# A change to a kernel

A Trainium2 kernel in raw Bass. Each change is traced through the code before it is run; then its result is given, and at the end why.

## The inputs

From the reference program:

~~~python
D_MODEL = 1024
BATCH = 1
SEQ = 512
DEPTH = 2
N_MIXERS = 2
N_HGRN_LAYERS = (DEPTH + 1) // 2
N_ATTN_LAYERS = DEPTH // 2
HGRN_EXPAND = 128
HGRN_HEADS = D_MODEL // HGRN_EXPAND
HGRN_KEY_DIM = HGRN_EXPAND
HGRN_VAL_DIM = D_MODEL // HGRN_HEADS
HGRN_QK_WIDTH = HGRN_HEADS * HGRN_KEY_DIM
HGRN_V_WIDTH = HGRN_HEADS * HGRN_VAL_DIM
HGRN_IN_WIDTH = 2 * HGRN_QK_WIDTH + 2 * HGRN_V_WIDTH
HGRN_CHUNK = 64
ATTN_HEAD_DIM = 128
DILATED_GROUPS = ((128, 1), (512, 4), (2048, 16))
HEADS_PER_GROUP = 4
N_GROUPS = len(DILATED_GROUPS)
ATTN_HEADS = HEADS_PER_GROUP * N_GROUPS
ATTN_WIDTH = ATTN_HEADS * ATTN_HEAD_DIM
ROPE_THETA = 10000.0
D_FF = ((8 * D_MODEL // 3 + 255) // 256) * 256
NORM_EPS = 1e-6
DEPTH_2 = 1
D_RNN = D_MODEL
RG_HEADS = 4
RG_BLOCK = D_RNN // RG_HEADS
RG_C = 8.0
CONV4_WIDTH = 4
D_CONV = D_MODEL
CONV3_WIDTH = 3
D_FF_2 = ((8 * D_MODEL + 3 * 256 - 1) // (3 * 256)) * 256
PLE_DIM = 256
EPS = 1e-6
W_IN = sum(IN_SPLITS)
_drawn_inputs = setup_inputs
def setup_inputs(seed=0):
    out = dict(first_inputs(seed))
    for name, value in second_inputs(seed + 1).items():
        if name != "x":
            out[name + "_2"] = value
    return out
def setup_inputs(seed=0):
    import zlib
    import numpy as np
    out = dict(_drawn_inputs(seed))
    spreads = {}
    factors = {'hgrn_out_norm': 3.08,
     'b_rg_r_2': 61.482,
     'b_rg_i_2': 32.893,
     'g_ple_2': 7.301,
     'norm_ffn': 3.586,
     'attn_w_qkv': 3.229,
     'attn_w_out': 3.226}
    for name, (base, spread) in spreads.items():
        noise = np.random.default_rng([zlib.crc32(name.encode()), seed]).standard_normal(out[name].shape)
        drawn = base * np.exp(spread * noise) if base else spread * noise
        out[name] = __import__('jax').numpy.asarray(drawn.astype(out[name].dtype))
    for name, factor in factors.items():
        out[name] = (out[name] * factor).astype(out[name].dtype)
    return out
~~~

## The kernel

This version passes the check below. Parts that the changes do not touch are left out, as marked.

~~~python
from contextlib import ExitStack
import itertools
import numpy as np
import concourse.bass as bass
from concourse import mybir
F32 = mybir.dt.float32
F32R = mybir.dt.float32r
U8 = mybir.dt.uint8
ALU = mybir.AluOpType
ACT = mybir.ActivationFunctionType
AX_X = mybir.AxisListType.X
P = 128
S = 512
# ... lines 14 to 17 left out
TT = S // P
HG = 8
AH = 12
GH = 4
# ... lines 22 to 25 left out
CUT = 32
# ... lines 27 to 71 left out
PAN = panel_plan()
# ... lines 73 to 91 left out
class Chain:
    def __init__(self, eng, sem):
        self.eng, self.sem, self.base, self.k, self.i, self.per = eng, sem, 0, 0, None, 0
    def now(self):
        return self.base + self.k if self.i is None else self.per * self.i + (self.base + self.k)
    def step(self, ins):
        ins.then_inc(self.sem, 1)
        self.k += 1
    def settle(self):
        self.eng.wait_ge(self.sem, self.now())
    def link(self, ins):
        self.step(ins)
        self.settle()
# ... lines 105 to 114 left out
def build(nc, wall, x_t, p_t, vecs_d, ident_d, cs_d, lmask_d, amask_d, sel_d, out_t):
    with ExitStack() as ctx:
        UNIT = 4 * S
        def sb(name, shape, dt=F32):
            return ctx.enter_context(nc.sbuf_tensor(name, shape, dt))
        def sem(name):
            return ctx.enter_context(nc.semaphore(name))
# ... lines 122 to 132 left out
        rstd = sb("rstd", [P, S])
        rcol = sb("rcol", [P, 2 * TT])
        ones_r = sb("ones_r", [P, P], F32R)
        ones = ones_r[:].bitcast(F32)
        ident = sb("ident", [P, P])
# ... lines 138 to 142 left out
        amask = sb("amask", [P, 4, P])
        region["sel"] = (nc.sbuf_base + 31) // 32 * 32
        sel = sb("sel", [P, GH, P])
        mst = sb("mst", [P, AH, TT])
# ... lines 147 to 154 left out
        def place(name, where, unit, shape, dt=F32):
            return nc.alloc_sbuf_tensor_at(name, shape, dt, offset=region[where] + int(unit * UNIT))
# ... lines 157 to 176 left out
        aqk = place("aqk", "a", 0, [P, 2 * AH, S])
        av = place("av", "a", 24, [P, 3, TT, S])
        o_raw = place("o_raw", "a", 0, [P, AH, S])
        ao_hi = place("ao_hi", "a", 12, [P, AH, S], F32R)
        ao_lo = place("ao_lo", "a", 24, [P, AH, S], F32R)
# ... lines 182 to 187 stand in the diff
        erow = place("erow", "a", 12, [GH, 3, S])
        fac = place("fac", "a", 36, [P, 3, S], F32R)
        trow = place("trow", "a", 39, [GH, S])
        x4 = place("x4", "a", 0, [P, KC, S])
        x4_hi = place("x4_hi", "a", 8, [P, KC, S], F32R)
# ... lines 193 to 203 left out
        sum_hi = [place(f"sum_hi{a}", where, 0, [P, S], F32R) for a, where in enumerate(("sq", "un"))]
        sum_lo = [place(f"sum_lo{a}", where, 1, [P, S], F32R) for a, where in enumerate(("sq", "un"))]
        p_hi = place("p_hi", "ssq2", 0, [P, 2, S], F32R)
        p_lo = place("p_lo", "un", 0, [P, 2, S], F32R)
        PB = [ctx.enter_context(nc.psum_tensor(f"bank{i}", [P, S], F32)) for i in range(8)]
        MS = PB[4]
# ... lines 210 to 223 left out
        group_free = sem("group_free")
# ... lines 225 to 236 left out
        columns_scaled = sem("columns_scaled")
# ... lines 238 to 281 left out
        rot_ready = sem("rot_ready")
        v_ready = sem("v_ready")
        qk_ready = sem("qk_ready")
        s_done = sem("s_done")
        max_ready = sem("max_ready")
# ... lines 287 to 292 stand in the diff
        sums_ready = sem("sums_ready")
        lrows_done = sem("lrows_done")
        lrow_ready = sem("lrow_ready")
        row_diff = sem("row_diff")
        row_exp = sem("row_exp")
        fac_made = sem("fac_made")
# ... lines 299 to 333 left out
        def wait_apart(eng, s, value):
            eng.wait_ge(s, value)
            eng.sem_inc(waits_apart, 1)
# ... lines 337 to 379 left out
        def score_bank(hd):
            return PB[5] if hd < GH else PB[5 + hd % 2]
        def turn_bank(hd):
            return PB[7] if hd < GH or hd % 2 == 0 else MS
        def weigh_bank(hd):
            return PB[7] if hd < GH else PB[(4, 5, 6, 7, 2, 3, 2, 3)[hd - GH]]
        def factor_bank(hd):
            return PB[(5, 6, 7, 4)[hd % 4]]
        def scores_of(hd):
            return s_ab[0 if hd < GH else hd % 2]
        def turned_scores(hd):
# ... lines 391 to 405 stand in the diff
            return (PB[6], PB[7]) if (g, t) == (0, 2) else (PB[0], PB[1]) if (g, t) == (0, 3) else pair(GRP[f"a{g}"] + t)
        def rg_banks(q):
            return [PB[n] for n in ((4, 5), (6, 7), (0, 1), (2, 3))[q]]
        def tokens(t):
            return slice(t * S // 2, (t + 1) * S // 2)
        def part_bank(t, c):
            return PB[5 + c] if t else pair(GRP["gate"] + 3)[c]
        def sum_bank(t):
            return PB[7] if t else MS
        def ple_banks(q):
            return (PB[5], PB[6]) if q == 2 else pair(GRP["ple"] + q)
        def rx_banks(t):
            return [PB[n] for n in ((0, 1), (2, 3), (6, 7), (4, 5))[t]]
        block = ctx.enter_context(nc.Block())
        @block.sync
        def _(sp):
            def load_panels(a, b):
                n = (b - a) // 2
                with sp.Fori(0, n) as i:
                    for s in range(2):
                        sp.wait_ge(lo_ready, i * 2 + (a + s - 1))
                        sp.dma_start(raw[:, (a + s) % 2, :], wall[i * 2 + (a + s)]).then_inc(raw_loaded[(a + s) % 2], 16)
                if (b - a) % 2:
                    sp.wait_ge(lo_ready, b - 2)
                    sp.dma_start(raw[:, (b - 1) % 2, :], wall[b - 1]).then_inc(raw_loaded[(b - 1) % 2], 16)
# ... lines 431 to 436 left out
            sp.dma_start(h[:, 0, :], x_v[:, 0, :]).then_inc(x0_loaded, 16)
            first_weights(0)
            sp.dma_start(h[:, 1, :], x_v[:, 1, :]).then_inc(x_loaded[0], 16)
            first_weights(1)
            for j in range(1, KC // 2):
                sp.dma_start(h[:, 2 * j:2 * j + 2, :], x_v[:, 2 * j:2 * j + 2, :]).then_inc(x_loaded[j], 16)
                first_weights(j + 1)
            for n in range(2, 4):
                sp.dma_start(raw[:, n % 2, :], wall[MIX[n]]).then_inc(raw_loaded[n % 2], 16)
            sp.dma_start(ident[:], ident_d).then_inc(const_loaded, 16)
            sp.dma_start(amask[:], amask_d).then_inc(const_loaded, 16)
            sp.dma_start(lmask_f[:], lmask_d).then_inc(const_loaded, 16)
            sp.wait_ge(consts_ready, 2)
            for a in (0, FAC_LO):
                sp.dma_start(sel[a:a + GH, :, :], sel_d).then_inc(const_loaded, 16)
            for n in range(4, HOUT):
                sp.wait_ge(lo_ready, n - 1)
                sp.dma_start(raw[:, n % 2, :], wall[MIX[n]]).then_inc(raw_loaded[n % 2], 16)
# ... lines 455 to 461 stand in the diff
            for p in range(PAN["ple"], PAN["end"]):
                at = PAN["end"] - 1 if p == PAN["ple"] else p - 1
                sp.wait_ge(lo_ready, p - 1)
                sp.dma_start(raw[:, p % 2, :], wall[at]).then_inc(raw_loaded[p % 2], 16)
            out_v = out_t.rearrange("(k p) s -> p k s", p=P)
            stores = ((0, 0, 2), (0, 2, 4), (0, 6, 8), (0, 4, 6), (1, 0, 2), (1, 2, 4), (1, 6, 8), (1, 4, 6))
            for t, a, b in stores:
                if a < OUT_SPLIT:
                    sp.wait_ge(out_ready, OUT_SPLIT * t + b)
                else:
                    sp.wait_ge(out_ready_pool, (KC - OUT_SPLIT) * (t + 1))
                sp.dma_start(out_v[:, a:b, tokens(t)], h[:, a:b, tokens(t)]).then_inc(out_stored, 16)
            sp.wait_ge(out_stored, 16 * len(stores))
        @block.gpsimd
        def _(pool):
# ... lines 477 to 500 left out
            def out_pieces(p, a, b):
# ... lines 502 to 508 left out
                if b == 4:
                    pool.wait_ge(out_lo, 4 * (p - HOUT) + 4)
                    pool.sem_inc(lo_ready, 1)
# ... lines 512 to 528 left out
            for n, (a, b) in enumerate(FIRST_PIECES):
                for p in range(2):
                    pool.wait_ge(first_hi, 2 * n + p + 1)
                    c = slice(a * HALF, b * HALF)
                    nc.gpsimd.tensor_tensor(first_wlo[p][:, c], first_raw[p][:, c], first_whi[p][:, c].bitcast(F32),
                                            ALU.subtract).then_inc(first_lo, 1)
            pool.wait_ge(first_lo, 2 * len(FIRST_PIECES))
            pool.sem_inc(lo_ready, 2)
# ... lines 537 to 566 left out
            for t in range(2):
# ... lines 568 to 570 left out
                for j in range(OUT_SPLIT, KC):
                    x = h[:, j, tokens(t)]
                    nc.gpsimd.tensor_tensor(x, x, rstd[:, tokens(t)], ALU.mult).then_inc(out_ready_pool, 1)
        @block.scalar
        def _(act):
            ch = Chain(act, act_chain)
            def af(out, in_, func, **k):
                return nc.scalar.activation(out, in_, func, **k)
            def conv(p, i=None, step=2):
# ... lines 580 to 584 left out
                else:
                    act.wait_ge(raw_loaded[s], i * (8 * step) + 16 * (p // 2))
                    act.wait_ge(panel_done, i * step + (p - 1))
                af(w_hi[:, s, :], raw[:, s, :], ACT.Copy).then_inc(hi_ready, 1)
# ... lines 589 to 600 left out
            def upper(m, j):
# ... lines 602 to 608 left out
                af(u_hi[:, j, :], h[:, j, :], ACT.Copy, scale=gain_of(m, j)).then_inc(uhi_ready, 1)
            def upper_sums(m):
                for a in range(2 if m == TWIN else 1):
                    act.wait_ge(sum_added, SQ0[m] + (2 * KC - 1 + a if m == TWIN else KC))
                    af(sum_hi[a][:], (ssq2 if a else ssq)[:], ACT.Copy).then_inc(sum_upper, 1)
            def norm_scale(m):
                act.wait_ge(ms_ready, m + 1)
                if m == TWIN:
                    ch.link(af(rstd2[:], MS[:], ACT.Ln, bias=eps[:, 0:1], scale=1.0 / DM))
                    af(rstd2[:], rstd2[:], ACT.Exp, scale=-0.5).then_inc(r4_ready, 1)
                    act.wait_ge(t5_ready, 1)
                    ch.link(af(rstd[:], sq[:, 0, :], ACT.Ln, bias=eps[:, 0:1], scale=1.0 / DM))
                    af(rstd[:], rstd[:], ACT.Exp, scale=-0.5).then_inc(r5_ready, 1)
                    return
                ch.step(af(rstd[:], MS[:], ACT.Ln, bias=eps[:, 0:1], scale=1.0 / DM))
                if m == 0:
                    ch.step(af(rcol[:, 0:TT], PB[5][:, 0:TT], ACT.Ln, bias=eps[:, 0:1], scale=1.0 / DM))
                ch.settle()
                af(rstd[:], rstd[:], ACT.Exp, scale=-0.5).then_inc(rstd_ready, 1)
                if m == 0:
# ... lines 629 to 638 stand in the diff
                        conv(p0 + per * q + t + 2)
                    if ahead and q < 2:
                        conv(p0 + per * (q + 1) + 1)
                    for j in (2 * q, 2 * q + 1):
                        upper(m, j)
# ... lines 644 to 680 left out
            act.sem_inc(hi_ready, 2)
# ... lines 682 to 701 left out
            def by_tokens(p0, g, n_th, col, tile):
                conv(p0 + 2)
                for t in range(TT):
# ... lines 705 to 709 left out
                    if t % 2:
                        ins.then_inc(group_free, 1)
# ... lines 712 to 742 left out
            def head_upper(hd):
                act.wait_ge(o_made, hd - (HG - 2) + 1)
                af(o_hi[:, hd, :], root_bank(hd)[:], ACT.Copy).then_inc(ohi_made, 1)
# ... lines 746 to 772 left out
            head_upper(HG - 2)
            head_upper(HG - 1)
            residual(PAN["hgrn_out"], 1, 1, ahead=True)
            ffn(0, 1)
            def exps(hd):
# ... lines 778 to 784 stand in the diff
                        ins = af(s_ab[1][:, n, :], s_ab[1][:, n, :], ACT.Exp, bias=cols[:, r + 1, n:n + 1],
                                 scale=ATT_SCALE, accum_out=cols[:, r + 3, n:n + 1])
                ins.then_inc(p_ready, 1)
            def turned(hd):
                act.wait_ge(pt_done, hd + 1)
                if hd < GH:
                    af(pt_b[:, 1:TT, :], MS[:, P:S].rearrange("p (n c) -> p n c", c=P), ACT.Copy)
                af(turned_scores(hd), turn_bank(hd)[:].rearrange("p (n c) -> p n c", c=P), ACT.Copy)\
                    .then_inc(pt_ready, 1)
            def halves(g, t):
                for c in range(2):
                    bank = qk_banks(g, t)[c]
                    act.wait_ge(qk_ready, 4 * g + t)
                    af(rot[0:64, c, :], bank[64:128, :], ACT.Copy)
                    af(rot[64:128, c, :], bank[0:64, :], ACT.Copy).then_inc(rot_ready, 1)
            def values(g, c):
                if c < TT - 1:
                    act.wait_ge(tok_done, (TT - 1) * (2 + g) + c + 1)
                else:
                    act.wait_ge(panel_done, (PAN["a0"] + 4, PAN["v1"], PAN["v2"])[g] + 2)
                k = (TT if g else 0) + c
# ... lines 806 to 819 stand in the diff
                af(ao_hi[:, hd, :], factor_bank(hd)[:], ACT.Copy).then_inc(aohi_ready, 1)
            for t in range(4):
                act.wait_ge(panel_done, PAN["a0"] + t + 1)
                if t == 0:
                    conv(PAN["a0"] + t + 2)
                    norm_scale(2)
                halves(0, t)
                if t:
                    conv(PAN["a0"] + t + 2)
                if t == 3:
                    column_scale()
            conv(PAN["a0"] + 6)
            for c in range(TT):
                values(0, c)
            conv(PAN["a0"] + 7)
            for g in (1, 2):
                for t in range(4):
                    p, hd = PAN[f"a{g}"] + t, 4 * (g - 1) + t
                    act.wait_ge(panel_done, p + 1)
                    if hd:
                        turned(hd - 1)
                    halves(g, t)
                    conv(p + 2)
                    exps(hd)
            conv(PAN["v1"] + 2)
            turned(7)
# ... lines 846 to 854 stand in the diff
            exps(10)
# ... lines 856 to 863 stand in the diff
            act.wait_ge(fac_zeroed, 1)
            for g in range(3):
                act.wait_ge(fac_made, g + 1)
                af(fac[0:GH, g, :], erow[:, g, :], ACT.Copy).then_inc(fac_upper, 1)
            values(2, 0)
# ... lines 869 to 888 left out
            for t in range(4):
# ... lines 890 to 896 left out
                for j in (2 * t, 2 * t + 1):
                    act.wait_ge(x4_made, j + 1)
                    af(x4_hi[:, j, :], x4[:, j, :], ACT.Copy).then_inc(x4_upper, 1)
# ... lines 900 to 902 left out
            act.wait_ge(group_free, GRP["rg"] + 2)
            for s in range(2):
                for q in range(4):
# ... lines 906 to 917 left out
                    if s == 0:
                        ins.then_inc(group_free, 1)
                    else:
                        act.wait_ge(ig_ready, 2 * q + 2)
                        act.sem_inc(group_free, 1)
# ... lines 923 to 944 left out
            for j in range(KC):
# ... lines 946 to 954 left out
                af(m_hi[:, j, :], un[:, s, :], ACT.Copy, scale=0.5).then_inc(mhi_ready, 1)
            residual(PAN["rg_out"], 1, 5)
            ffn(2, 5)
            for q in range(4):
# ... lines 959 to 962 left out
                for c in range(2):
                    ins = af(side[:, 2 * q + c, :], ple_banks(q)[c][:], ACT.Copy)
                    if q == 0 and c == 0:
                        act.wait_ge(group_free, GRP["ple"] + 2)
                ins.then_inc(group_free, 1)
# ... lines 968 to 990 left out
            def last_factor(t):
                af(sum_bank(t)[:, tokens(t)], rstd[:, tokens(t)], ACT.Exp, scale=-0.5).then_inc(rstd_ready, 1)
            def last_factor_out(t):
                act.wait_ge(rstd_ready, 8 + t)
                af(rstd[:, tokens(t)], rstd[:, tokens(t)], ACT.Exp, scale=-0.5).then_inc(rstd_out, 1)
# ... lines 996 to 1014 left out
        def _(dve):
            ch = Chain(dve, dve_chain)
            tt, ts, stt = nc.vector.tensor_tensor, nc.vector.tensor_scalar, nc.vector.scalar_tensor_tensor
            cp = nc.vector.tensor_copy
            def lower(m, j):
                dve.wait_ge(uhi_ready, KC * m + j + 1)
                stt(u_lo[:, j, :], h[:, j, :], vec(GAIN[m] + (KC if m == TWIN else 0), j), u_hi[:, j, :].bitcast(F32),
                    ALU.mult, ALU.subtract).then_inc(u_ready, 1)
# ... lines 1023 to 1033 left out
            def residual(p0, g0, per, r, m):
                for q in range(4):
                    dve.wait_ge(panel_done, p0 + per * (q + 1))
                    for c in range(2):
                        j = 2 * q + c
                        tt(h[:, j, :], h[:, j, :], pair(g0 + q)[c][:], ALU.add).then_inc(h_ready, 1)
                    dve.wait_ge(h_ready, KC * r + 2 * q + 2)
                    dve.sem_inc(group_free, 1)
# ... lines 1042 to 1051 left out
            def scaled_pair(g, tiles, ready, before):
                for c in range(2):
                    tt(tiles[c], pair(g)[c][:], rstd[:], ALU.mult).then_inc(ready, 1)
                dve.wait_ge(ready, before + 2)
                dve.sem_inc(group_free, 1)
            def ffn(f, r, m):
                dve.wait_ge(rstd_ready, m + 1)
                with dve.Fori(0, FT // 2) as i:
                    ch.enter(i, 4)
                    for s in range(2):
                        g = GRP[f"up{f}"] + s
                        dve.wait_ge(panel_done, i * 2 + (PAN[f"up{f}"] + s + 1))
                        tt(sq[:, s, :], pair(g)[0][:], rstd[:], ALU.mult).then_inc(sgin_ready, 1)
                        tt(un[:, s, :], pair(g)[1][:], rstd[:], ALU.mult).then_inc(group_free, 1)
                        dve.wait_ge(group_free, i * 2 + (g + 3))
# ... lines 1067 to 1069 left out
                        tt(act_lo[:, i * 2 + s, :], un[:, s, :], act_hi[:, i * 2 + s, :].bitcast(F32),
                           ALU.subtract).then_inc(act_ready, 1)
                ch.leave(FT // 2)
                if f == 2:
                    dve.wait_ge(p_loaded, 16)
                    ch.link(cp(p_hi[:], un[:]))
                    tt(p_lo[:], un[:], p_hi[:].bitcast(F32), ALU.subtract).then_inc(pf_ready, 1)
                residual(PAN[f"down{f}"], GRP[f"down{f}"], 3, r, m + 1)
            dve.wait_ge(vecs_loaded, 16)
            def first_sums(j):
                total = PB[6][:]
                dve.wait_ge(sq_ready, j + 1)
                if j == 1:
                    tt(total, first_sq[:, 0, :], first_sq[:, 1, :], ALU.add).then_inc(sum_added, 2)
                elif j:
                    dve.wait_ge(sum_added, j)
                    tt(total if j < KC - 1 else ssq[:], total, first_sq[:, j, :], ALU.add).then_inc(sum_added, 1)
# ... lines 1087 to 1111 left out
            def both_scaled(n, t, ready, before):
# ... lines 1113 to 1116 left out
                dve.sem_inc(group_free, 1)
# ... lines 1118 to 1129 left out
            def keys(p):
# ... lines 1131 to 1133 left out
                ts(key[p % 2][:], forget[:], -1.0, 1.0, ALU.mult, ALU.add).then_inc(key_ready, 1)
# ... lines 1135 to 1155 left out
            def take_products(p, a):
                n = 2 * STEPS * p + a
                dve.wait_ge(lev_done, n + 1)
                bank = PB[5 + a][:].rearrange("p (n c) -> p n c", c=P)
                s3 = scores[(2 * p + a) % 4][:].rearrange("p (n c) -> p n c", c=P)
                own = lmask[:, len(LEVELS):len(LEVELS) + 1, :].to_broadcast([P, TT, P])
                nc.vector.copy_predicated(s3, own, bank).then_inc(lev_free, 1)
            def take_level(p, l):
# ... lines 1164 to 1166 left out
                bank = level_bank(l)[:].rearrange("p (a n c) -> p a n c", a=2 * TT, c=span_of(l))
                nc.vector.copy_predicated(later_half(scores_of_pair[p % 2][:], l), level_mask(l), bank)\
                    .then_inc(lev_free, 2)
            def chunk_states(hd):
                bank, to = tail_bank(hd), states_of(hd)
# ... lines 1172 to 1188 left out
            def head_normed(hd):
# ... lines 1190 to 1194 left out
                tt(o_lo[:, hd, :], out, o_hi[:, hd, :].bitcast(F32), ALU.subtract).then_inc(oh_ready, 1)
# ... lines 1196 to 1200 left out
            def last_lower(hd):
                dve.wait_ge(ohi_made, hd - (HG - 2) + 1)
                tt(o_lo[:, hd, :], root_bank(hd)[:], o_hi[:, hd, :].bitcast(F32), ALU.subtract).then_inc(oh_ready, 1)
# ... lines 1204 to 1228 left out
            cp(lmask[:], lmask_f[:]).then_inc(masks_ready, 1)
# ... lines 1230 to 1233 left out
            cp(sel_r[:], sel[:]).then_inc(sel_ready, 1)
# ... lines 1235 to 1274 left out
            def rotate(g, t):
                for c in range(2):
                    j = (t // 2) * AH + GH * g + 2 * (t % 2) + c
                    dve.wait_ge(rot_ready, 2 * (4 * g + t) + c + 1)
                    bank = qk_banks(g, t)[c][:]
                    ch.step(tt(bank, bank, cs[:, 0, :], ALU.mult))
                    ch.link(tt(rot[:, c, :], rot[:, c, :], cs[:, 1, :], ALU.mult))
                    if g:
                        ins = tt(by_tile(aqk[:, j, :]), by_four(bank), by_four(rot[:, c, :]), ALU.add)
                    else:
                        ins = tt(aqk[:, j, :], bank, rot[:, c, :], ALU.add)
                ins.then_inc(qk_ready, 1)
                dve.wait_ge(qk_ready, 4 * g + t + 1)
                dve.sem_inc(group_free, 1)
            def spread(k, n=TT):
# ... lines 1290 to 1304 stand in the diff
                ch.settle()
                ts(cols[:, r + 1, :], mst[:, hd, :], -ATT_SCALE, None, ALU.mult).then_inc(max_ready, 1)
            def head_sums(hd):
                r = 4 * (hd % 2)
                dve.wait_ge(p_ready, hd + 1)
                if hd < GH:
# ... lines 1311 to 1320 stand in the diff
                ins = tt(cs[:, a, :], cs[:, a, :], rstd[:], ALU.mult)
            ch.link(ins)
            for t in range(4):
                rotate(0, t)
            for g in (1, 2):
                for t in range(4):
# ... lines 1327 to 1329 left out
                        head_sums(hd - 1)
                    maxima(hd)
                    if 0 < hd <= GH:
                        attended(hd - 1)
            nc.vector.memset(fac[:].bitcast(F32), 0.0).then_inc(fac_zeroed, 1)
# ... lines 1335 to 1350 stand in the diff
            ch.settle()
            dve.sem_inc(sums_ready, 1)
# ... lines 1353 to 1359 stand in the diff
            ch.link(nc.vector.reciprocal(trow[:], trow[:]))
            for g in range(3):
# ... lines 1362 to 1367 stand in the diff
                    .then_inc(fac_ready, 1)
            def weighted(hd):
                dve.wait_ge(fac_done, hd + 1)
                dve.wait_ge(oraw_ready, hd + 1)
                bank = factor_bank(hd)[:]
                tt(bank, o_raw[:, hd, :], bank, ALU.mult).then_inc(prod_ready, 1)
            for first in (0, 6):
                weighted(first)
                for hd in range(first, first + 6):
# ... lines 1377 to 1379 left out
                    tt(ao_lo[:, hd, :], factor_bank(hd)[:], ao_hi[:, hd, :].bitcast(F32), ALU.subtract)\
                        .then_inc(ao_ready, 1)
            residual(PAN["attn_out"], GRP["attn_out"], 2, 2, 3)
# ... lines 1383 to 1385 left out
            tt(sq[:, 0, :], sq[:, 0, :], PB[5][:], ALU.mult).then_inc(t5_ready, 1)
            dve.wait_ge(r5_ready, 1)
            ch.link(tt(rstd[:], rstd[:], rstd2[:], ALU.mult))
            dve.sem_inc(rstd_ready, 1)
            def rx_scale(t):
                dve.wait_ge(panel_done, PAN["rx"] + t + 1)
                for c in range(2):
                    b = rx_banks(t)[c][:]
                    tt(b, b, rstd[:], ALU.mult).then_inc(rx_scaled, 1)
            def rx_taps(t):
# ... lines 1396 to 1410 left out
                if t < 2:
                    dve.sem_inc(group_free, 1 if t else 3)
            def x4_lower(t):
                for j in (2 * t, 2 * t + 1):
                    dve.wait_ge(x4_upper, j + 1)
                    tt(x4_lo[:, j, :], x4[:, j, :], x4_hi[:, j, :].bitcast(F32), ALU.subtract).then_inc(x4_ready, 1)
# ... lines 1417 to 1423 left out
            for j in range(KC):
# ... lines 1425 to 1433 left out
                stt(cc[:, j, 1:S], b[:, 0:S - 1], vec(w + KC, 0), cc[:, j, 1:S], ALU.mult, ALU.add)\
                    .then_inc(group_free, 1)
# ... lines 1436 to 1445 left out
            for j in range(KC):
                s, g = j % 2, GRP["bg"] + j
                dve.wait_ge(decay_ready, 3 * j + 3)
                stt(m2[:, j, :], asq[:, s, :], 1.0, sq[:, s, :], ALU.add, ALU.mult).then_inc(m2_ready, 1)
                dve.wait_ge(panel_done, PAN["bg"] + j + 1)
                tt(un[:, s, :], pair(g)[1][:], rstd[:], ALU.mult).then_inc(bin_ready, 1)
                tt(gel[:, s, :], pair(g)[0][:], rstd[:], ALU.mult).then_inc(group_free, 1)
                if j >= 4:
                    scan(j - 4)
                dve.wait_ge(group_free, g + 3)
# ... lines 1456 to 1458 left out
            for j in range(KC):
                s, g = j % 2, GRP["yg"] + j
                dve.wait_ge(panel_done, PAN["yg"] + j + 1)
                tt(sq[:, s, :], pair(g)[0][:], rstd[:], ALU.mult).then_inc(yin_ready, 1)
                tt(un[:, s, :], pair(g)[1][:], rstd[:], ALU.mult).then_inc(yin_ready, 1)
                dve.wait_ge(yin_ready, 2 * j + 2)
                dve.sem_inc(group_free, 1)
# ... lines 1466 to 1470 left out
                tt(un[:, s, :], un[:, s, :], cc[:, j, :], ALU.add).then_inc(merged_ready, 1)
# ... lines 1472 to 1477 left out
            def gated(j, n, cut):
# ... lines 1479 to 1481 left out
                stt(h[:, j, cut], x, 0.5, h[:, j, cut], ALU.mult, ALU.add).then_inc(h_ready, 1)
# ... lines 1483 to 1486 left out
            for q in range(3):
                g = GRP["gate"] + q
                dve.wait_ge(panel_done, PAN["gate"] + q + 1)
                for c in range(2):
                    tt(sgate[:, 2 * q + c, :], pair(g)[c][:], rstd[:], ALU.mult).then_inc(pin_ready, 1)
                dve.wait_ge(pin_ready, 2 * q + 2)
                if q == 0:
                    dve.wait_ge(group_free, GRP["gate"] + 2)
                dve.sem_inc(group_free, 1)
# ... lines 1496 to 1535 left out
        def _(pe):
            def mm(out, lhsT, rhs, start=True, stop=True):
                return nc.tensor.matmul(out, lhsT, rhs, start=start, stop=stop, skip_group_check=True)
            def at(c, i, step):
                return c if i is None else i * step + c
            def panel(p, g, x_hi, x_lo, i=None, pstep=2, gstep=2, ks=tuple(range(KC)), first=True, last=True,
# ... lines 1542 to 1548 left out
                elif first:
                    pe.wait_ge(group_free, at(g + 1, i, gstep))
# ... lines 1551 to 1577 left out
            def first_panels():
# ... lines 1579 to 1588 left out
                pe.wait_ge(group_free, 2)
# ... lines 1590 to 1618 left out
            def by_tokens(p0, g, n_th, tile_of, beside=None):
                for s in range(2):
# ... lines 1621 to 1624 left out
                    for t in range(TT):
                        if s == 0 and t % 2 == 0 and n_th == 2:
                            pe.wait_ge(qk_ready, 2 + t // 2)
                        elif s == 0 and t % 2 == 0 and (n_th or t):
                            pe.wait_ge(group_free, g + t // 2 + 1)
# ... lines 1630 to 1636 left out
                        elif s:
# ... lines 1638 to 1640 left out
            def norm(m):
                if 0 < m < 6:
                    for a, bank in enumerate((MS, PB[5]) if m == TWIN else (MS,)):
                        pe.wait_ge(sum_split, splits_before(m) + a + 1)
                        mm(bank[:], ones_r[:], sum_hi[a][:], True, False)
                        ins = mm(bank[:], ones_r[:], sum_lo[a][:], False, True)
                else:
                    pe.wait_ge(sum_added, SQ0[m] + KC)
                    ins = mm(MS[:], ones[:], ssq[:])
                if m == 0:
                    for t in range(TT):
                        ins = mm(PB[5][:, t:t + 1], near(ssq, t), ones[:, 0:1])
                ins.then_inc(ms_ready, 1)
# ... lines 1654 to 1661 stand in the diff
                mm(sum_bank(t)[:, tokens(t)], ones[:], ssq[:, tokens(t)], True, False)
                for c in range(2):
                    pe.wait_ge(sq_ready, SQ0[7] + 6 + 2 * t + c + 1)
                    ins = mm(sum_bank(t)[:, tokens(t)], ones[:], sq8[:, 6 + c, tokens(t)], False, c == 1)
                ins.then_inc(ms_ready, 1)
            def last_gates(p, g):
                w = [t[:, p % 2, :].rearrange("p (k c) -> p k c", c=HALF) for t in (w_hi, w_lo)]
                def part(t, c, k, v, x, first, last):
                    return mm(part_bank(t, c)[:, tokens(t)], v[:, k, c * P:(c + 1) * P], x[:, k, tokens(t)], first, last)
                pe.wait_ge(hi_ready, p + 1)
                pe.wait_ge(group_free, g + 1)
# ... lines 1673 to 1689 left out
            def near(t, n):
                return t[:, n * P:(n + 1) * P]
            def far(t, n):
# ... lines 1693 to 1696 left out
            pe.sem_inc(group_free, 2)
# ... lines 1698 to 1703 left out
            def k_step(n, k, x_hi, x_lo):
                w = [t[:, n % 2, :].rearrange("p (k c) -> p k c", c=HALF) for t in (w_hi, w_lo)]
                if k == 0:
                    if n < HOUT:
                        pe.wait_ge(lo_ready, n + 1)
                    pe.wait_ge(group_free, n + 1)
# ... lines 1710 to 1768 left out
            def outputs(hd):
# ... lines 1770 to 1772 left out
                bank = tail_bank(hd)
# ... lines 1774 to 1779 left out
            def mean_squares(hd):
# ... lines 1781 to 1783 left out
                mm(root_bank(hd)[:], ones[:], sq[:, hd % 2, :]).then_inc(oms_done, 1)
# ... lines 1785 to 1827 left out
            def score(hd):
                pe.wait_ge(qk_ready, 4 * (hd // GH + 1))
                if hd == 0:
                    pe.wait_ge(v_ready, 1)
                if hd:
# ... lines 1833 to 1838 stand in the diff
                ins.then_inc(s_done, 1)
            def turn(hd):
                pe.wait_ge(p_ready, hd + 1)
                if 0 < hd <= GH:
                    pe.wait_ge(oraw_ready, hd)
                elif hd:
                    pe.wait_ge(pt_ready, hd - 1)
                for n in range(TT):
                    ins = nc.tensor.transpose(near(turn_bank(hd), n), scores_of(hd)[:, n, :], ident[:])
                    if hd < GH and n:
                        ins = nc.tensor.transpose(near(MS, n), s_ab[1][:, n, :], ident[:])
                ins.then_inc(pt_done, 1)
            def weigh(hd):
# ... lines 1852 to 1860 stand in the diff
            def rows(src, done):
                for g in range(3):
                    for n in range(TT):
                        ins = nc.tensor.transpose(PB[5 + g][0:GH, n * P:(n + 1) * P],
                                                  src[:, GH * g:GH * (g + 1), n], ident[:])
                ins.then_inc(done, 1)
            def factor(hd):
                pe.wait_ge(fac_ready, hd // GH + 1)
                if hd < 4:
                    pe.wait_ge(oraw_ready, 2 * GH)
                else:
                    pe.wait_ge(ao_ready, hd - 3)
                mm(factor_bank(hd)[:], sel_r[:, hd % GH, :], fac[:, hd // GH, :]).then_inc(fac_done, 1)
            panel(PAN["a0"], GRP["a0"], u_hi, u_lo, inputs=(u_ready, KC * 2))
            panel(PAN["a0"] + 1, GRP["a0"] + 1, u_hi, u_lo, m=2)
            panel(PAN["a0"] + 2, GRP["a0"] + 2, u_hi, u_lo, banks=qk_banks(0, 2), free=(group_free, GRP["a0"] + 2))
            token_columns()
            panel(PAN["a0"] + 3, GRP["a0"] + 3, u_hi, u_lo, banks=qk_banks(0, 3), free=(qk_ready, 1))
            by_tokens(PAN["a0"] + 4, GRP["a0"] + 4, 2, near)
            for t in range(4):
                panel(PAN["a1"] + t, GRP["a1"] + t, u_hi, u_lo)
                if t:
                    turn(t - 1)
# ... lines 1884 to 1889 left out
            for t in range(4):
                panel(PAN["a2"] + t, GRP["a2"] + t, u_hi, u_lo, beside=beside_a2 if t == 1 else None)
                turn(t + 3)
                score(t + 4)
            def beside_v1(s, t):
                if (s, t) == (0, 3):
# ... lines 1896 to 1910 stand in the diff
                    pe.wait_ge(row_diff, 1)
                    pe.wait_ge(sums_ready, 1)
# ... lines 1913 to 1922 stand in the diff
                    pe.wait_ge(sel_ready, 1)
                    factor(0)
                    factor(1)
                elif (s, t) == (1, 2):
                    factor(2)
                    factor(3)
                elif (s, t) == (1, 3):
                    factor(4)
                    factor(5)
            by_tokens(PAN["v1"], GRP["v1"], 3, far, beside_v1)
# ... lines 1933 to 1945 stand in the diff
            def beside_second(n):
                if n in (1, 2):
                    factor(n + 9)
            panel(p, g, ao_hi, ao_lo, ks=cuts[0], last=False, inputs=(ao_ready, 0), beside=beside_first)
            factor(8)
            factor(9)
# ... lines 1952 to 1962 left out
            for s in range(2):
# ... lines 1964 to 1966 left out
                for q in range(4):
                    g = GRP["rg"] + 4 * s + q
                    pe.wait_ge(group_free, g - 1)
# ... lines 1970 to 1985 left out
            for q in range(4):
                if q != 2:
                    pe.wait_ge(group_free, GRP["ple"] + q + 1)
# ... lines 1989 to 2010 left out
def _panels(i):
# ... lines 2012 to 2031 left out
    up2, down2 = ffn(i["w_gate_up_2"][0], i["w_down_2"][0])
# ... lines 2033 to 2039 left out
    out += whole(i["w_out_2"][0], 0, 4) + up2 + down2
# ... lines 2041 to 2049 left out
def _constants():
    inv = 1.0 / (np.float32(10000.0) ** (np.arange(0, P, 2, dtype=np.float32) / np.float32(P)))
    ang = inv.astype(np.float32)[:, None] * np.arange(S, dtype=np.float32)[None, :]
    cos, sin = np.cos(ang), np.sin(ang)
    cs = np.stack([np.concatenate([cos, cos]), np.concatenate([-sin, sin])], axis=1)
# ... lines 2055 to 2061 stand in the diff
        sel[k, k] = 1.0
    return np.eye(P, dtype=np.float32), cs.astype(np.float32), lmask, amask.astype(np.float32), sel
def kernel(**inputs):
    import concourse.bacc as _bacc
    from concourse.bass_utils import run_bass_kernel_spmd as _run
    i = {k: np.asarray(v) for k, v in inputs.items()}
    ident, cs, lmask, amask, sel = _constants()
    arrays = {
        "wall": _panels(i), "x_t": np.ascontiguousarray(i["x"][0].T), "p_t": np.ascontiguousarray(i["p_2"][0, 0].T),
        "vecs_in": np.ascontiguousarray(_vecs(i)), "ident_in": ident, "cs_in": cs, "lmask_in": lmask,
        "amask_in": amask, "sel_in": sel,
# ... lines 2073 to 2080 left out
~~~

## The check

Each version is built for the chip and then run in the instruction-level simulator with its race detector on. The run must end, and the outputs must be finite and agree with the reference within bounds. A version can fail by a data race, a semaphore race, a deadlock, NaN or inf, wrong values, a read of memory that it has not written, or a refusal by the build. The simulator fills memory that was never written with NaN and refuses most reads of bytes that still belong to an earlier tile. The race detector takes semaphore waits and drains, with what follows from them, as order. Queue order serves between TensorE's matmuls and transposes, except in the row-tile case below; on another engine it does not order a compute instruction's write after an earlier compute instruction's read, whatever the distance. It also counts as data races, when nothing orders them, two engines on one PSUM bank and 32-partition quadrant, reads included; two matmuls from different row tiles of one tiling mode into one bank and quadrant; and two Pool instructions in which different Q7 cores both read or both write the same 16 partitions, the cores being counted from each operand's start partition. A wait on an engine's compute instruction covers its earlier compute instructions. Most reads of SBUF or PSUM bytes last written under another tensor's name are refused, padding included.

## Change 1, to the kernel above

~~~diff
--- before.py
+++ after.py
@@ -182,6 +182,7 @@
         cs = place("cs", "a", 36, [P, 2, S])
         rot = place("rot", "a", 38, [P, 2, S])
         s_ab = [place("s_a", "a", 40, [P, TT, P]), place("s_b", "a", 41, [P, TT, P])]
+        av_moved = [place(f"av_moved{n}", "a", unit, [P, S]) for n, unit in enumerate((42, 43, 38, 39))]
         pt_a = place("pt_a", "a", 42, [P, TT, P])
         pt_b = place("pt_b", "a", 43, [P, TT, P])
         sel_r = place("sel_r", "sel", 0, [P, GH, P], F32R)
@@ -287,6 +288,9 @@
         p_ready = sem("p_ready")
         pt_done = sem("pt_done")
         pt_ready = sem("pt_ready")
+        blocks_turned = sem("blocks_turned")
+        v2_taken = sem("v2_taken")
+        v_moved = sem("v_moved")
         pv_done = sem("pv_done")
         oraw_ready = sem("oraw_ready")
         mrows_done = sem("mrows_done")
@@ -391,15 +395,21 @@
             return pt_a[:] if hd < GH else aqk[:, AH + hd, :].rearrange("p (n c) -> p n c", c=P)
         def row_bank(g):
             t = PB[5 + g][0:GH, :]
-            return t.rearrange("p (r a) -> p a r", r=TT) if g else t.rearrange("p (a r) -> p a r", r=TT)
-        def in_order(t):
+            return by_residue(t, g) if g else in_order(t)
+        def in_order(t, g=1):
+            if g == 2:
+                return t.rearrange("p (a b r) -> p a b r", b=TT, r=TT)
             return t.rearrange("p (a r) -> p a r", r=TT)
         def lrow(g):
             return ssq[0:GH, :] if g == 2 else sq[0:GH, g, :]
         def by_four(t):
             return t.rearrange("p (a r) -> p r a", r=TT)
-        def by_residue(t):
+        def by_residue(t, g=1):
+            if g == 2:
+                return t.rearrange("p (r b a) -> p a b r", r=TT, b=TT)
             return t.rearrange("p (r a) -> p a r", r=TT)
+        def blocks_of(hd):
+            return s_ab[hd % 2][:].rearrange("p n c -> p (n c)")[:, 0:TT * CUT]
         def by_tile(t):
             return t.rearrange("p (r a) -> p r a", r=TT)
         def qk_banks(g, t):
@@ -455,7 +465,15 @@
             load_panels(HOUT, PAN["a0"] + 2)
             sp.wait_ge(panel_done, PAN["a0"])
             sp.dma_start(cs[:], cs_d).then_inc(cs_loaded, 16)
-            load_panels(PAN["a0"] + 2, PAN["down2"] + 4)
+            load_panels(PAN["a0"] + 2, PAN["attn_out"] + 2)
+            sp.wait_ge(pv_done, GH)
+            sp.wait_ge(qk_ready, 12)
+            sp.wait_ge(fac_made, 3)
+            for n in range(TT):
+                sp.wait_ge(v2_taken, n + 1)
+                for b in range(TT):
+                    sp.dma_start(av_moved[n][CUT * b:CUT * (b + 1), :], av[b::TT, 2, n, :]).then_inc(v_moved, 16)
+            load_panels(PAN["attn_out"] + 2, PAN["down2"] + 4)
             sp.wait_ge(act_ready, 3 * FT)
             sp.dma_start(un[:], p_t.rearrange("(k p) s -> p k s", p=P)).then_inc(p_loaded, 16)
             load_panels(PAN["down2"] + 4, PAN["ple"])
@@ -629,10 +647,9 @@
                     ch.link(af(rcol[:, 0:TT], rcol[:, 0:TT], ACT.Exp, scale=-0.5))
             def column_scale():
                 act.wait_ge(columns_done, 1)
-                for n, bank in enumerate((PB[5], MS)):
-                    af(rcol[:, n * TT:(n + 1) * TT], bank[:].rearrange("p (k c) -> p k c", c=P)[:, :, 0], ACT.Copy)\
-                        .then_inc(columns_scaled, 1)
-                act.wait_ge(columns_scaled, 2)
+                bank = PB[5][:, 0:2 * TT * CUT].rearrange("p (k c) -> p k c", c=CUT)
+                af(rcol[:], bank[:, :, 0], ACT.Copy).then_inc(columns_scaled, 1)
+                act.wait_ge(columns_scaled, 1)
             def residual(p0, per, m, ahead=False):
                 for q in range(4):
                     for t in range(per - 1):
@@ -778,7 +795,7 @@
                 act.wait_ge(max_ready, hd + 1)
                 r = 4 * (hd % 2)
                 for n in range(TT):
-                    s_n = scores_of(hd)[:, n, :]
+                    s_n = scores_of(hd)[:, n, :] if hd < 2 * GH else blocks_of(hd)[:, n * CUT:(n + 1) * CUT]
                     ins = af(s_n, s_n, ACT.Exp, bias=cols[:, r + 1, n:n + 1], scale=ATT_SCALE,
                              accum_out=lst[:, hd, n:n + 1])
                     if hd < GH and n:
@@ -806,14 +823,19 @@
                 if (g, c) == (0, TT - 1):
                     act.wait_ge(group_free, GRP["a1"] + 1)
                 ins = af(av[:, g, c, :], token_bank(2 + g, c)[:], ACT.Copy, scale=rcol[:, k:k + 1])
-                if c % 2:
+                if g == 2:
+                    ins.then_inc(v2_taken, 1)
+                    if c % 2:
+                        act.wait_ge(v2_taken, c + 1)
+                        act.sem_inc(group_free, 1)
+                elif c % 2:
                     ins.then_inc(group_free, 1)
                 if c == TT - 1:
                     act.wait_ge(group_free, GRP[f"v{g}" if g else "a1"] + (4 if g else 2))
                     act.sem_inc(v_ready, 1)
             def attended(hd):
                 act.wait_ge(pv_done, hd + 1)
-                af(in_order(o_raw[:, hd, :]), by_residue(weigh_bank(hd)[:]), ACT.Copy)\
+                af(in_order(o_raw[:, hd, :], hd // GH), by_residue(weigh_bank(hd)[:], hd // GH), ACT.Copy)\
                     .then_inc(oraw_ready, 1)
             def weighted_upper(hd):
                 act.wait_ge(prod_ready, hd + 1)
@@ -846,9 +868,7 @@
             exps(8)
             exps(9)
             values(1, 0)
-            turned(8)
             values(1, 1)
-            turned(9)
             values(1, 2)
             values(1, 3)
             conv(PAN["v1"] + 3)
@@ -856,8 +876,6 @@
             exps(11)
             act.wait_ge(row_diff, 1)
             af(erow[:], erow[:], ACT.Exp, scale=ATT_SCALE).then_inc(row_exp, 1)
-            turned(10)
-            turned(11)
             conv(PAN["v2"] + 2)
             for hd in range(4, 6):
                 attended(hd)
@@ -1290,15 +1308,23 @@
                 return amask[:, k:k + 1, :].to_broadcast([P, n, P])
             def maxima(hd):
                 r = 4 * (hd % 2)
-                s_h = scores_of(hd)
+                s_h = scores_of(hd)[:]
                 dve.wait_ge(s_done, hd + 1)
                 bank = score_bank(hd)[:].rearrange("p (n c) -> p n c", c=P)
-                ch.step(tt(s_h[:], bank, spread(0 if hd < 2 * GH else 2), ALU.add))
+                if hd >= 2 * GH + 2:
+                    dve.wait_ge(blocks_turned, hd - 2 * GH - 1)
+                if hd >= 2 * GH:
+                    s_h = blocks_of(hd).rearrange("p (n c) -> p n c", c=CUT)
+                    bank = score_bank(hd)[:, 0:TT * CUT].rearrange("p (n c) -> p n c", c=CUT)
+                    mask = amask[:, 2:3, 0:CUT].to_broadcast([P, TT, CUT])
+                else:
+                    mask = spread(0)
+                ch.step(tt(s_h, bank, mask, ALU.add))
                 if hd < GH:
                     prev = PB[6][:, P:S].rearrange("p (n c) -> p n c", c=P)
                     ch.step(tt(s_ab[1][:, 1:TT, :], prev, spread(1, TT - 1), ALU.add))
                 ch.settle()
-                ch.step(nc.vector.tensor_reduce(mst[:, hd, :], s_h[:], AX_X, ALU.max))
+                ch.step(nc.vector.tensor_reduce(mst[:, hd, :], s_h, AX_X, ALU.max))
                 if hd < GH:
                     ch.link(nc.vector.tensor_reduce(cols[:, r + 3, 1:TT], s_ab[1][:, 1:TT, :], AX_X, ALU.max))
                     ch.step(tt(mst[:, hd, 1:TT], mst[:, hd, 1:TT], cols[:, r + 3, 1:TT], ALU.max))
@@ -1311,10 +1337,20 @@
                     ch.step(tt(lst[:, hd, 1:TT], lst[:, hd, 1:TT], cols[:, r + 3, 1:TT], ALU.add))
             def attended(hd):
                 dve.wait_ge(pv_done, hd + 1)
-                if hd < GH:
+                g = hd // GH
+                if g == 0:
                     cp(o_raw[:, hd, :], weigh_bank(hd)[:]).then_inc(oraw_ready, 1)
                 else:
-                    cp(in_order(o_raw[:, hd, :]), by_residue(weigh_bank(hd)[:])).then_inc(oraw_ready, 1)
+                    cp(in_order(o_raw[:, hd, :], g), by_residue(weigh_bank(hd)[:], g)).then_inc(oraw_ready, 1)
+            def cleared(hd):
+                ch.step(nc.vector.memset(turned_scores(hd), 0.0))
+            def turned(hd):
+                dve.wait_ge(p_ready, hd + 1)
+                ch.settle()
+                for b in range(TT):
+                    rows = slice(CUT * b, CUT * (b + 1))
+                    ins = nc.vector.transpose(turned_scores(hd)[rows, :, rows], blocks_of(hd)[rows, :])
+                ins.then_inc(blocks_turned, 1)
             dve.wait_ge(cs_loaded, 16)
             dve.wait_ge(rstd_ready, 3)
             for a in range(2):
@@ -1335,16 +1371,22 @@
             head_sums(7)
             maxima(8)
             maxima(9)
+            cleared(8)
             head_sums(8)
+            turned(8)
             maxima(10)
+            cleared(9)
             head_sums(9)
+            turned(9)
             maxima(11)
+            cleared(10)
+            cleared(11)
             dve.wait_ge(mrows_done, 1)
             ch.link(cp(trow[:], PB[5][0:GH, :]))
             for g in (1, 2):
-                ch.link(tt(in_order(trow[:]), in_order(trow[:]), row_bank(g), ALU.max))
+                ch.link(tt(in_order(trow[:], g), in_order(trow[:], g), row_bank(g), ALU.max))
             for g in range(3):
-                ins = tt(in_order(erow[:, g, :]), row_bank(g), in_order(trow[:]), ALU.subtract)
+                ins = tt(in_order(erow[:, g, :], g), row_bank(g), in_order(trow[:], g), ALU.subtract)
             ins.then_inc(row_diff, 1)
             head_sums(10)
             head_sums(11)
@@ -1353,7 +1395,7 @@
             dve.wait_ge(row_exp, 1)
             dve.wait_ge(lrows_done, 1)
             for g in range(3):
-                tt(in_order(lrow(g)), row_bank(g), in_order(erow[:, g, :]), ALU.mult).then_inc(lrow_ready, 1)
+                tt(in_order(lrow(g), g), row_bank(g), in_order(erow[:, g, :], g), ALU.mult).then_inc(lrow_ready, 1)
             dve.wait_ge(lrow_ready, 3)
             ch.link(tt(trow[:], lrow(0), lrow(1), ALU.add))
             ch.link(tt(trow[:], trow[:], lrow(2), ALU.add))
@@ -1362,6 +1404,8 @@
                 tt(erow[:, g, :], erow[:, g, :], trow[:], ALU.mult).then_inc(fac_made, 1)
             for hd in (6, 7):
                 attended(hd)
+            turned(10)
+            turned(11)
             for g in range(3):
                 dve.wait_ge(fac_upper, g + 1)
                 tt(fac[FAC_LO:FAC_LO + GH, g, :], erow[:, g, :], fac[0:GH, g, :].bitcast(F32), ALU.subtract)\
@@ -1654,8 +1698,9 @@
             def token_columns():
                 pe.wait_ge(rstd_ready, 3)
                 for k in range(2 * TT):
-                    bank, tile_of = ((PB[5], near), (MS, far))[k // TT]
-                    ins = nc.tensor.transpose(near(bank, k % TT), tile_of(rstd, k % TT), ident[:])
+                    tile_of = (near, far)[k // TT]
+                    ins = nc.tensor.transpose(PB[5][:, k * CUT:(k + 1) * CUT], tile_of(rstd[0:CUT, :], k % TT),
+                                              ident[0:CUT, 0:CUT])
                 ins.then_inc(columns_done, 1)
             def last_sum(t):
                 pe.wait_ge(sum_added, SQ0[7] + 6)
@@ -1833,6 +1878,11 @@
                     pe.wait_ge(max_ready, hd if hd <= GH else hd - 1)
                 q, k = aqk[:, hd, :], aqk[:, AH + hd, :]
                 for n in range(TT):
+                    if hd >= 2 * GH:
+                        for b in range(TT):
+                            ins = mm(score_bank(hd)[CUT * b:CUT * (b + 1), CUT * n:CUT * (n + 1)], near(q, n)[:, b::TT],
+                                     near(k, n)[:, b::TT])
+                        continue
                     ins = mm(near(score_bank(hd), n), near(q, n), near(k, n))
                     if hd < GH and n:
                         ins = mm(near(PB[6], n), near(q, n), near(k, n - 1))
@@ -1852,9 +1902,13 @@
                 g, c = hd // GH, (hd % GH) * P
                 bank = weigh_bank(hd)
                 pe.wait_ge(v_ready, g + 1)
-                pe.wait_ge(pt_ready, hd + 1)
+                if g < 2:
+                    pe.wait_ge(pt_ready, hd + 1)
+                else:
+                    pe.wait_ge(blocks_turned, hd - 2 * GH + 1)
+                    pe.wait_ge(v_moved, 16 * TT * TT)
                 for n in range(TT):
-                    ins = mm(near(bank, n), av[:, g, n, c:c + P], turned_scores(hd)[:, n, :], True, g > 0 or n == 0)
+                    ins = mm(near(bank, n), (av_moved[n] if g == 2 else av[:, g, n, :])[:, c:c + P], turned_scores(hd)[:, n, :], True, g > 0 or n == 0)
                     if g == 0 and n:
                         ins = mm(near(bank, n), av[:, g, n - 1, c:c + P], pt_b[:, n, :], False, True)
                 ins.then_inc(pv_done, 1)
@@ -1896,15 +1950,12 @@
                     turn(7)
                     score(8)
                     score(9)
-                elif (s, t) == (1, 1):
-                    turn(8)
                 elif (s, t) == (1, 2):
-                    turn(9)
                     score(10)
                     score(11)
                 elif (s, t) == (1, 3):
                     pe.wait_ge(max_ready, AH)
-                    pe.wait_ge(pt_ready, 10)
+                    pe.wait_ge(pt_ready, 2 * GH)
                     rows(mst, mrows_done)
             def beside_v2(s, t):
                 if (s, t) == (0, 2):
@@ -1913,10 +1964,7 @@
                     rows(lst, lrows_done)
                 elif (s, t) == (0, 3):
                     pe.wait_ge(lrow_ready, 3)
-                    turn(10)
-                    turn(11)
                 elif (s, t) == (1, 0):
-                    pe.wait_ge(pt_ready, AH)
                     for hd in (4, 5, 6, 7):
                         weigh(hd)
                 elif (s, t) == (1, 1):
@@ -1933,13 +1981,12 @@
             by_tokens(PAN["v2"], GRP["v2"], 4, far, beside_v2)
             p, g, cuts = PAN["attn_out"], GRP["attn_out"], (range(0, 6), range(6, AH))
             def beside_first(n):
-                if n == 1:
+                if n == 3:
+                    factor(6)
+                    factor(7)
                     pe.wait_ge(group_free, GRP["attn_out"] + 2)
                     weigh(8)
                     weigh(9)
-                elif n == 3:
-                    factor(6)
-                    factor(7)
                 elif n in (4, 5):
                     pe.wait_ge(oraw_ready, n + 5)
                     weigh(n + 6)
@@ -2055,7 +2102,7 @@
     a, b = np.meshgrid(np.arange(P), np.arange(P), indexing="ij")
     lm = [(a // (2 * m) == b // (2 * m)) & (a % (2 * m) < m) & (b % (2 * m) >= m) for m in LEVELS]
     lmask = np.stack([*lm, a == b], axis=1).astype(np.float32)
-    am = [b <= a, b >= a, (b <= a) & (b % 4 == a % 4)]
+    am = [b <= a, b >= a, b <= a % CUT]
     amask = np.stack([np.where(m, 0.0, MASKED) for m in am] + [lm[0].astype(np.float64)], axis=1)
     sel = np.zeros((GH, GH, P), np.float32)
     for k in range(GH):
~~~

### Trace

1. The diff in order.
   - `av_moved` adds four [P, S] tiles in region "a" at units 42, 43, 38, 39.
   - Three semaphores are added: `blocks_turned`, `v2_taken`, `v_moved`.
   - `row_bank`, `in_order` and `by_residue` gain a 4-D form for g == 2. `blocks_of` views the first 128 columns of `s_ab`.
   - SP splits `load_panels` at attn_out+2 and issues 16 DMAs from `av` to `av_moved`.
   - `column_scale` and `token_columns` use PB[5] alone, with 32-column slots.
   - ACT: `exps` takes blocks for hd >= 8, `values(2, c)` raises `v2_taken`, and `turned(8..11)` goes.
   - DVE: `maxima` works on 32-wide blocks. `cleared` and `turned` are new.
   - PE: `score` for hd >= 8 becomes 16 matmuls of 32x32. `weigh` for g == 2 reads `av_moved`. `turn(8..11)` goes, and `beside_first` is reordered.
   - The third mask becomes `b <= a % CUT`.

2. Token columns. Each k transposes `rstd[0:CUT, ...]`, which is [32, 128], into `PB[5][:, k*32:(k+1)*32]`, which is [128, 32], with a 32x32 identity. The slots for k = 0..7 end at column 256 = 2*TT*CUT. `column_scale` reads column 0 of each slot into `rcol` [P, 8]. One increment of `columns_scaled` meets the wait for 1. The counts agree.

3. Scores for hd 8..11. Output rows 32b..32b+31 and columns 32n..32n+31 hold q and k at positions b, b+4, ... of tile n. For n = 0..3 and b = 0..3 all 128 rows by 128 columns are written, which is exactly what `maxima` reads from the bank. The start partitions 0/32/64/96 are those the Trainium skill allows for column tiles. All matmuls use K = 128, so no two row tiles meet in a bank. Within a block the residues are equal, so `b <= a % CUT` replaces the old residue test correctly.

4. Reuse of `s_ab`. `maxima(10)` overwrites `s_ab[0]` and waits for `blocks_turned` >= 1, which `turned(8)` gives. `maxima(11)` waits for 2, given by `turned(9)`, which stands before it. On DVE the order is maxima 8, 9, turned(8), maxima(10), turned(9), maxima(11). No cycle is found here.

5. Turned blocks. `cleared(hd)` zeroes `aqk[:, AH+hd]`. Does the score still need those bytes as k? `cleared(8)` follows `maxima(9)`, which waited for `s_done` 10. `cleared(9)` follows `maxima(10)`, and `cleared(10)` and `cleared(11)` follow `maxima(11)`. All come after their scores. `ch.settle()` in `turned` orders each memset before the transposes. Each transpose takes [32, 128] to a [32, 4, 32] view as 32x32 blocks, which the Trainium skill gives as the Vector transpose unit. Off-diagonal blocks stay zero, under the name `aqk`.

6. The move. For n, `v2_taken` >= n+1 covers `values(2, n)`. Each DMA moves 32 rows `b::TT` into rows 32b..32b+31. There are 16 DMAs of 16, so `v_moved` ends at 256 = 16*TT*TT, which is the value `weigh` waits for. Since 256 is the full total, no partial count can pass it.

7. Can SP stall the panels? Before attn_out+2 it waits for `pv_done` 4, `qk_ready` 12, `fac_made` 3 and `v2_taken` 4. The printed producers need the a2, v1 and v2 panels, which are loaded in the earlier range. `weigh(8)` runs beside attn_out's first panels, of which two are already loaded. No cycle closes on the printed lines.

8. Who else uses the destination bytes? UNIT is 2048 bytes, one [P, 512] float32 row.
   - Unit 42 is `pt_a` and unit 43 is `pt_b`. Their last readers are `weigh(0..3)`, covered by `pv_done` >= GH.
   - Unit 39 is `rot[:, 1]` and `trow`. `rot` is covered by `qk_ready` 12. The last use of `trow`, `tt(erow[:, g, :], erow[:, g, :], trow[:], ALU.mult)`, raises `fac_made` and is covered by 3.
   - Unit 38 is `rot[:, 0]`. It is also in `fac = place("fac", "a", 36, [P, 3, S], F32R)`. That tile takes 3*512*4 = 6144 bytes, which is units 36, 37 and 38. So `av_moved[2]` is exactly `fac[:, 2, :]`.

9. Is `fac[:, 2, :]` dead when DMA n = 2 runs? No. `factor(8)` to `factor(11)` have hd // GH = 2 and read `fac[:, 2, :]` as moving operand. They come after `weigh(8)` in PE order: `weigh(8)` and `weigh(9)` are in `beside_first` at n == 3, and `factor(8)` follows that panel. `weigh(8)` has already waited for all 256 of `v_moved`. The two tiles therefore must both be live in the same bytes, on every schedule.

10. Which orders exist around the overlap?
   - ACT's `af(fac[0:GH, g, :], ...)` precedes `values(2, 0)` on ACT, so `v2_taken` >= 3 covers it.
   - DVE then runs `attended(6)`, `attended(7)`, `turned(10)`, `turned(11)`, and for g = 2 executes `tt(fac[FAC_LO:FAC_LO + GH, g, :], erow[:, g, :], fac[0:GH, g, :].bitcast(F32), ...)`, raising `fac_ready` to 3.
   - SP waits for no `fac_ready`. `fac_made` 3 is raised before this instruction, so it does not cover it.
   - `v2_taken` comes from ACT, and `values(2, 2)` follows PE's `tok_done` 15. The `fac_ready` waits on PE near there are 1 in `factor(0..3)` and 2 in `factor(4)` and `factor(5)`. Neither covers the g = 2 instruction, which is the third.

11. Could an unseen ACT wait close it? ACT lines 869 to 888 are left out. A `weighted_upper` placed before `values(2, 2)` would wait on `prod_ready`, raised by DVE after the fac loop, and would order the DVE accesses before the DMA. The printed lines show no such order. Even then the DMA overwrites `fac[:, 2, :]`, and `factor(8)` reads bytes last written as `av_moved2`, which the check refuses.

12. The remaining places. `ao_lo` units 32..35 cover `av[:, 2]`, the DMA source. `ao_lo[8]` needs `o_raw[8]`, hence `weigh(8)`, hence the finished moves. `ao_hi[8..11]` lies on the turned scores and likewise follows the matching `weigh`. These close.

13. Weighing. The clash of `av_moved[2]` with `fac[:, 2, :]` is certain. On the printed waits, the DVE read and write of `fac` for g = 2 and the SP DMA write of the same bytes have no order, and they come before `factor(8)`. The forecast is a data race there. The refused read in `factor(8)` is what would remain if the omitted ACT lines order the pair.

Verdict before the run: it fails with a data race (chance of passing: 4 in 100).

### Result

The version read memory that it had not written, or went out of bounds.

~~~text
RuntimeError: Attempt to read data for sbuf tensor fac_92 (id: 75) accessed memory that's potentially conflicting with
  - av_moved2_86 (line 156, 
~~~

## Trying a fix

Steps 8 and 9 found this: `av_moved2` in the message is `av_moved[2]` at unit 38, and `fac_92` holds that unit. The cut message names no reader. Unit 11 suits: query 11 is dead, and `attended(11)` writes `o_raw` there only after every `weigh`.

~~~diff
--- before.py
+++ after.py
@@ -183,5 +183,5 @@
         rot = place("rot", "a", 38, [P, 2, S])
         s_ab = [place("s_a", "a", 40, [P, TT, P]), place("s_b", "a", 41, [P, TT, P])]
-        av_moved = [place(f"av_moved{n}", "a", unit, [P, S]) for n, unit in enumerate((42, 43, 38, 39))]
+        av_moved = [place(f"av_moved{n}", "a", unit, [P, S]) for n, unit in enumerate((42, 43, 11, 39))]
         pt_a = place("pt_a", "a", 42, [P, TT, P])
         pt_b = place("pt_b", "a", 43, [P, TT, P])
~~~

SP's wait for `fac_made` 3 follows `maxima(11)`, which waited for `s_done` 12, so `score(11)` has read unit 11 before the DMA writes it. `attended(11)` waits for `pv_done` 12, after all reads of the moved values. No count or space changes. What remains is a fault that the first one hid: the order of `attended(8)` in left-out lines, the Vector transpose's 3-D output, or values of the new layout. A pass is likelier than not. Chance of passing: 77 in 100.

The patched version passed the check.

The pass confirms that unit 11 serves and that nothing else in the version fails this check; the patched version was not run on a chip. Some placements in region "a" are left out, so that no other live tile uses unit 11 rests on the pass, not on the printed lines. The patch cures the fault: no moved value shares bytes with `fac` any more. It adds no wait and gives up no overlap and no part of the change. Units 8 to 10 would not serve alike, since `attended(8)` to `attended(10)` need not wait for `weigh(11)`.

## Why change 1 failed

The deciding rule comes from the check: most reads of SBUF or PSUM bytes last written under another tensor's name are refused. Before the change, unit 38 passed once from `rot` to `fac`, after the last `rotate`, and in the printed lines nothing wrote it under another name until the factors were read.

The reader is likely `factor(8)`.

A chip can be harmed (not run): where the third move lands after the DVE's g = 2 instruction, `factor(8)` to `factor(11)` would use value rows as factors.

The trace in hindsight. Step 13 went wrong. It called the clash certain but forecast the race between the DVE's g = 2 instruction and the SP write. That race rested on finding no order, which step 11 had itself left open. The certain consequence in the printed code was the read of `fac` after the overwrite, which steps 9 and 11 held, so the refused read should have been ranked first.

Step 10 also listed only the `fac_ready` waits of `factor(4)` and `factor(5)`. They wait on `pe.wait_ge(ao_ready, hd - 3)` as well, and `ao_ready` is raised by DVE after the whole fac loop, so those waits do cover the g = 2 instruction. That alone does not order the DMA.

The patched version has neither the overlap nor the possible race on these bytes.

To carry over. When a change places a new tile in a hand-laid region, compare its units with all the units of every tile there and find each old tile's last read. If the new write is ordered before such a read and nothing rewrites those bytes under the old name in between, rank the refused read above a race whose missing order may stand in lines left out.
